# A change to a kernel

A Trainium2 kernel in Tile for eight cores. Each change is traced through the code before it is run; then its result is given, and at the end why.

## The inputs

From the reference program:

~~~python
D_MODEL = 2048
BATCH = 1
SEQ = 512
DEPTH = 1
CTX_LEN = 256
GRID_W = 64
N_DIR = 2
MIX_WIDTH = D_MODEL
GLA_HEADS = 4
GLA_WIDTH = MIX_WIDTH // 2
GLA_DV = GLA_WIDTH // GLA_HEADS
GLA_DK = GLA_DV // 2
GLA_LR = 16
GLA_NORMALIZER = 16.0
MLSTM_HEADS = 4
MLSTM_WIDTH = MIX_WIDTH - GLA_WIDTH
MLSTM_DV = MLSTM_WIDTH // MLSTM_HEADS
MLSTM_DK = MLSTM_DV // 2
CHUNK = 64
D_FF = 128 * ((8 * D_MODEL // 3 + 127) // 128)
CONV_K = 3
EPS = 1e-6
PROJ_SIZES = (GLA_HEADS * GLA_DK, GLA_HEADS * GLA_DK, GLA_WIDTH, GLA_WIDTH, GLA_LR,
              MLSTM_HEADS * MLSTM_DK, MLSTM_HEADS * MLSTM_DK, MLSTM_WIDTH, MLSTM_WIDTH,
              N_DIR * 2 * MLSTM_HEADS)
PROJ_WIDTH = sum(PROJ_SIZES)
PROJ_SPLITS = tuple(int(s) for s in np.cumsum(PROJ_SIZES)[:-1])
kernel_name = 'hymba_gla_mlstm_convffn_prefix_block'
_drawn_inputs = setup_float32
def setup_float32(seed: int = 0) -> dict:
    key = jax.random.key(0)
    ks = jax.random.split(key, 20)
    f32 = jnp.float32
    L = DEPTH
    def nrm(k, shape, s):
        return jax.random.normal(k, shape, f32) * s
    gate_base = jnp.array([0.0, 3.0], f32)[None, None, :, None]
    return {
        'x': nrm(ks[0], (BATCH, SEQ, D_MODEL), 1.0),
        'c': nrm(ks[1], (BATCH, D_MODEL), 1.0),
        'ctx': nrm(ks[2], (BATCH, CTX_LEN, D_MODEL), 1.0),
        'c_ctx': nrm(ks[3], (D_MODEL,), 1.0),
        'w_mod': nrm(ks[4], (L, D_MODEL, 6 * D_MODEL), D_MODEL ** -0.5),
        'b_mod': nrm(ks[5], (L, 6 * D_MODEL), 0.01),
        'g_norm1': 1.0 + nrm(ks[6], (L, D_MODEL), 0.05),
        'g_norm2': 1.0 + nrm(ks[7], (L, D_MODEL), 0.05),
        'w_in': nrm(ks[8], (L, D_MODEL, PROJ_WIDTH), D_MODEL ** -0.5),
        'gla_w_lr': nrm(ks[9], (L, N_DIR, GLA_LR, GLA_HEADS * GLA_DK), GLA_LR ** -0.5),
        'gla_b_lr': nrm(ks[10], (L, N_DIR, GLA_HEADS * GLA_DK), 0.1),
        'mlstm_b_gate': gate_base + nrm(ks[11], (L, N_DIR, 2, MLSTM_HEADS), 0.1),
        'gla_g_norm': 1.0 + nrm(ks[12], (L, GLA_DV), 0.05),
        'mlstm_g_norm': 1.0 + nrm(ks[13], (L, MLSTM_DV), 0.05),
        'w_out': nrm(ks[14], (L, MIX_WIDTH, D_MODEL), MIX_WIDTH ** -0.5),
        'w_up': nrm(ks[15], (L, D_MODEL, 2 * D_FF), D_MODEL ** -0.5),
        'conv_w': nrm(ks[16], (L, CONV_K, CONV_K, D_FF), 1.0 / CONV_K),
        'conv_b': nrm(ks[17], (L, D_FF), 0.01),
        'w_down': nrm(ks[18], (L, D_FF, D_MODEL), D_FF ** -0.5),
        'g_final': 1.0 + nrm(ks[19], (D_MODEL,), 0.05),
    }
def setup_float32(seed=0):
    import zlib
    import numpy as np
    out = dict(_drawn_inputs(seed))
    spreads = {}
    factors = {'b_mod': 2.802,
     'gla_b_lr': 2.848,
     'gla_g_norm': 3.113,
     'mlstm_g_norm': 4.485,
     'conv_b': 21.515}
    for name, (base, spread) in spreads.items():
        noise = np.random.default_rng([zlib.crc32(name.encode()), seed]).standard_normal(out[name].shape)
        drawn = base * np.exp(spread * noise) if base else spread * noise
        out[name] = __import__('jax').numpy.asarray(drawn.astype(out[name].dtype))
    for name, factor in factors.items():
        out[name] = (out[name] * factor).astype(out[name].dtype)
    return out
def setup_inputs():
    return {k: jnp.asarray(v).astype(jnp.bfloat16) for k, v in setup_float32(0).items()}
~~~

## The kernel

This version passes the check below. Parts that the changes do not touch are left out, as marked.

~~~python
from concourse import mybir
import concourse.bass as bass
import concourse.tile as tile
F32 = mybir.dt.float32
BF = mybir.dt.bfloat16
A = mybir.ActivationFunctionType
OP = mybir.AluOpType
X = mybir.AxisListType.X
G = [list(range(8))]
D = 2048
KT = 16
EPS = 1e-6
ALL = ("core_a", "core_b", "hbm")
def input_shard_spec():
    return {
        "w_out": (None, None, ALL),
        "w_down": (None, ALL, None),
    }
def kernel(tc, ins, outs):
    nc = tc.nc
    pid = nc.partition_id()
    kind = pid // 4
# ... lines 23 to 25 left out
    pool = es.enter_context(tc.tile_pool(name="p", bufs=1))
    pp = es.enter_context(tc.tile_pool(name="ps", bufs=8, space=bass.MemoryType.PSUM))
    def psum(dt=F32, name="bank"):
        return pp.tile([128, 512 if dt == F32 else 1024], dt, name=name, tag="b")
    DI = mybir.DependencyInfo(mybir.DependencyClass.Sync, mybir.DependencyReason.DATA)
    hist = []
    def after(i, j):
        tc.add_manual_dep(i.ins, j.ins.name, mybir.DependencyInfo(mybir.DependencyClass.NoSync, mybir.DependencyReason.DATA),
                          reason="order")
        return i
    class Seq:
        def __init__(self, e):
            self.e, self.on, self.last = e, False, None
        def __getattr__(self, n):
            f = getattr(self.e, n)
            def call(*a, **k):
                i = f(*a, **k)
                if self.on and hasattr(i, "ins"):
                    if self.last is not None:
                        after(i, self.last)
                    self.last = i
                return i
            return call
    V, S, P, T = Seq(nc.vector), Seq(nc.scalar), nc.gpsimd, Seq(nc.tensor)
    def in_order(*engs):
        for e in (V, S, T):
            e.on, e.last = e in engs, None
    def dma(out, in_, depth=3):
        i = nc.sync.dma_start(out=out, in_=in_)
        if len(hist) >= depth:
            tc.add_manual_dep(i.ins, hist[-depth].ins.name, DI, reason="pace")
        hist.append(i)
        return i
    ident = pool.tile([128, 128], BF, name="ident")
    V.memset(ident[:], 1.0)
    P.affine_select(out=ident[:], in_=ident[:], pattern=[[1, 128]], compare_op=OP.is_equal,
                    fill=0.0, base=0, channel_multiplier=-1)
    identf = pool.tile([128, 128], F32, name="identf")
    V.tensor_copy(identf[:], ident[:])
    onesf = pool.tile([128, 128], F32, name="onesf")
    V.memset(onesf[:], 1.0)
    ones = pool.tile([33, 128], BF, name="ones")
    V.memset(ones[:], 1.0)
    onecol = pool.tile([128, 1], BF, name="onecol")
    V.memset(onecol[:], 1.0)
    mhalf = pool.tile([128, 8], F32, name="mhalf")
    V.memset(mhalf[:], -0.5)
    m01, mbig = [], []
    for d in range(2):
        sgn = 1 if d == 0 else -1
        for lst, v0, v1, nm in ((m01, 1.0, 0.0, "m01"), (mbig, 0.0, 1e30, "mbig")):
            mk = pool.tile([128, 128], BF, name=f"{nm}{d}")
            P.memset(mk[:], v0)
            P.affine_select(out=mk[:], in_=mk[:], pattern=[[sgn, 128]], compare_op=OP.is_ge, fill=v1, base=0,
                            channel_multiplier=-sgn)
            lst.append(mk)
    sd = nc.scalar.dma_start
    def rows(ap, n):
        return ap.rearrange("(r q) -> r q", q=128)
# ... lines 85 to 87 left out
    cv = pool.tile([52, 128], BF, name="cv")
# ... lines 89 to 92 left out
    wm1 = [pool.tile([128, 8, 512], BF, name=f"wm1{j}", tag="g", bufs=4) for j in range(2)]
    for j in range(4):
        dma(out=wm1[j // 2][:, 4 * (j % 2):4 * (j % 2) + 4, :], in_=wmod[:, 4 * j:4 * j + 4, bass.ds(pid * 512, 512)])
    xs = pool.tile([128, 6, D], BF, name="xs", tag="x24")
    cr = ins["ctx"][0].rearrange("(t p) d -> p t d", p=128)
    xr = ins["x"][0].rearrange("(t p) d -> p t d", p=128)
    W = pool.tile([128, KT, 784], BF, name="W", tag="W")
# ... lines 100 to 106 left out
    n1 = pool.tile([18, 128], BF, name="n1")
    n2 = pool.tile([5, 256], BF, name="n2")
    gbn = pool.tile([128, 4], BF, name="gbn")
    wlr = pool.tile([32, 2, 128], BF, name="wlr")
    V.memset(wlr[:], 0.0)
    gnb = pool.tile([128, 2, 256], BF, name="gnb")
    cwn = pool.tile([10, 688], BF, name="cwn")
# ... lines 114 to 137 left out
    xo = pool.tile([128, 4, 256], BF, name="xo", tag="yT")
    dma(out=xo[:], in_=xr[:, :, bass.ds(pid * 256, 256)])
    wm2 = []
    for j in range(4):
        t_ = pool.tile([128, KT, 256], BF, name=f"wm2_{j}", tag="g", bufs=4)
        for i in range(2):
            dma(out=t_[:, 8 * i:8 * i + 8, :], in_=wmod[:, 8 * i:8 * i + 8, bass.ds(pid * 256 + (j + 2) * 2048, 256)])
        wm2.append(t_)
    wo = pool.tile([128, KT, 256], BF, name="wo")
    wor = ins["w_out"][0].rearrange("(k p) n -> p k n", p=128)
    for i in range(2):
        dma(out=wo[:, 8 * i:8 * i + 8, :], in_=wor[:, 8 * i:8 * i + 8, :])
    wus = [pool.tile([128, 8, 1376], BF, name="wu0", tag="x24"), pool.tile([128, 8, 1376], BF, name="wu1", tag="wu1")]
# ... lines 151 to 158 left out
    vt = pool.tile([128, 80], F32, name="vt")
    V.tensor_copy(vt[:, 0:52], pv[:, 0:52])
    th = pool.tile([128, 32], F32, name="th")
    S.activation(th[:], vt[:, 0:32], A.Tanh, scale=0.5)
    V.tensor_scalar(out=th[:], in0=th[:], scalar1=1.0, scalar2=0.5, op0=OP.add, op1=OP.mult)
    cact = pool.tile([128, KT, 2], BF, name="cact")
    V.tensor_tensor(out=cact[:].rearrange("p k s -> p s k"), in0=th[:].rearrange("p (s k) -> p s k", s=2),
                    in1=vt[:, 0:32].rearrange("p (s k) -> p s k", s=2), op=OP.mult)
    G1, BM1, GF, BM2, G2, GLB = 32, 48, 52, 68, 76, 78
    in_order(V, S, T)
    m1 = pool.tile([128, 4, 2], F32, name="m1")
# ... lines 170 to 174 left out
    V.tensor_tensor(out=m1[:], in0=pm[:, 0:8].rearrange("p (m s) -> p m s", s=2),
                    in1=vt[:, BM1:BM1 + 4].unsqueeze(2).broadcast_to([128, 4, 2]), op=OP.add)
    mg = pool.tile([128, 8, 8], F32, name="mg")
# ... lines 178 to 182 left out
    ssq = pool.tile([128, 7], F32, name="ssq")
    rs1 = pool.tile([128, 6], F32, name="rs1")
    def square(t):
        junk = pool.tile([128, D], BF, name="junk", tag="junk", bufs=1)
        if t == 4:
            V.tensor_tensor_reduce(out=junk[:], in0=xs[:, t, :], in1=xs[:, t, :], scale=1.0, scalar=0.0,
                                   op0=OP.mult, op1=OP.add, accum_out=ssq[:, t:t + 1])
            return
        n_ = D // 2 if t == 1 else D
        S.activation(junk[:, 0:n_], xs[:, t, 0:n_], A.Square, accum_out=ssq[:, t:t + 1])
        if t == 1:
            V.tensor_tensor_reduce(out=junk[:, n_:], in0=xs[:, t, n_:], in1=xs[:, t, n_:], scale=1.0, scalar=0.0,
                                   op0=OP.mult, op1=OP.add, accum_out=ssq[:, 6:7])
            V.tensor_tensor(out=ssq[:, 1:2], in0=ssq[:, 1:2], in1=ssq[:, 6:7], op=OP.add)
    def rstd(u):
        us = slice(2 * u, 2 * u + 2)
        V.tensor_scalar(out=ssq[:, us], in0=ssq[:, us], scalar1=1.0 / D, scalar2=EPS, op0=OP.mult, op1=OP.add)
        P.tensor_tensor(out=rs1[:, us], in0=ssq[:, us], in1=mhalf[:, 0:2], op=OP.pow)
    def scale(u):
        for t in (2 * u, 2 * u + 1):
            V.tensor_scalar(out=xs[:, t, :], in0=xs[:, t, :], scalar1=rs1[:, t:t + 1], scalar2=None, op0=OP.mult)
    square(0)
    square(1)
# ... lines 206 to 208 left out
    a1 = pool.tile([128, KT, 2], F32, name="a1")
    V.tensor_scalar(out=a1[:], in0=mgv[:, 1], scalar1=1.0, scalar2=None, op0=OP.add)
    V.tensor_tensor(out=a1[:], in0=a1[:], in1=vt[:, G1:G1 + 16].unsqueeze(2).broadcast_to([128, KT, 2]), op=OP.mult)
    sh1t = pool.tile([128, KT, 2], F32, name="sh1t")
    V.tensor_copy(sh1t[:], sh1)
    scale(0)
    hT = pool.tile([128, KT, 768], BF, name="hT", tag="hT")
    ws2 = pool.tile([128, KT, 112], BF, name="ws2", tag="ws2")
# ... lines 217 to 222 left out
    gb4 = pool.tile([128, 1], F32, name="gb4")
    P.memset(gb4[:], 0.0)
    qT = pool.tile([128, 512], BF, name="qT")
    kT = pool.tile([128, 768], BF, name="kT")
    sm = pool.tile([128, 768], F32, name="sm", tag="sm")
    va_ = pool.tile([128, 6, 260], BF, name="vaug", tag="va4")
    P.memset(va_[:, :, 256:257], 1.0)
    gth = pool.tile([128, 4, 256], BF, name="gth", tag="gth")
    def q_mm(pq, u):
        for k in range(KT):
            T.matmul(pq[:, 256 * u - 256:256 * u], lhsT=W[:, k, 0:128], rhs=hT[:, k, 256 * u:256 * u + 256], start=k == 0, stop=k == KT - 1)
    def q_out(pq, u):
        V.tensor_scalar(out=qT[:, 256 * u - 256:256 * u], in0=pq[:, 256 * u - 256:256 * u], scalar1=128.0 ** -0.5, scalar2=None, op0=OP.mult)
    def v_mm(pv_, tt, hf=None):
        hf = tt % 2 if hf is None else hf
        for k in range(KT):
            T.matmul(pv_[:, hf * 256:hf * 256 + 256], lhsT=hT[:, k, tt * 128:tt * 128 + 128], rhs=W[:, k, 256:512],
                     start=k == 0, stop=k == KT - 1)
    def v_out(j, pv_):
        return S.copy(va_[:, 2 * j:2 * j + 2, 0:256], pv_[:].rearrange("p (t f) -> p t f", t=2))
    xoT = pool.tile([128, 2, 512], BF, name="xoT")
    cvt = pool.tile([128, 60], F32, name="cvt")
    def vectors():
# ... lines 246 to 251 left out
        for f in range(6):
            n_ = 128 if f < 5 else 48
            T.transpose(pv2[0:n_, f * 10:f * 10 + 10], cwn[:, f * 128:f * 128 + n_], ident[0:10, 0:10])
        V.tensor_copy(cvt[:, 0:50], pv2[:, 0:50])
# ... lines 256 to 262 left out
        for m in range(2):
            V.tensor_copy(vt[:, BM2 + m:BM2 + 10:2], pv1[:, 18 + 6 * m:23 + 6 * m])
    def transposes(u, on_act, mid=None):
        s = 1 if u == 0 else 0
        cs = slice(256 * u, 256 * u + 256)
        for k4 in range(4):
            if k4 == 1 and mid is not None:
                mid()
            pt = psum(BF, "pt")
# ... lines 272 to 276 left out
            for kk in range(4):
                k = k4 * 4 + kk
                src = pt[:, kk * 256:kk * 256 + 256]
                if k4 in on_act:
                    S.activation(hT[:, k, cs], src, A.Identity, bias=sh1t[:, k, s:s + 1], scale=a1[:, k, s:s + 1])
                else:
                    V.tensor_scalar(out=hT[:, k, cs], in0=src, scalar1=a1[:, k, s:s + 1], scalar2=sh1t[:, k, s:s + 1],
                                    op0=OP.mult, op1=OP.add)
    def k_mm(u):
        pk = psum(F32, "pk")
        for k in range(KT):
            T.matmul(pk[:, 0:256], lhsT=W[:, k, 128:256], rhs=hT[:, k, 256 * u:256 * u + 256], start=k == 0, stop=k == KT - 1)
        return pk
    def k_out(u, pk):
        V.tensor_copy(kT[:, 256 * u:256 * u + 256], pk[:, 0:256])
    def s_mm(u):
        px = psum(F32, "px")
        for k in range(KT):
            T.matmul(px[0:97, 0:256], lhsT=ws2[:, k, 0:97], rhs=hT[:, k, 256 * u:256 * u + 256], start=k == 0, stop=k == KT - 1)
        return px
    def s_out(u, px):
        S.activation(sm[0:97, 256 * u:256 * u + 256], px[0:97, 0:256], A.Identity, bias=gb4[0:97, :])
# ... lines 299 to 305 left out
    for d in range(2):
        for g in range(2):
            r_ = 64 * g + 32 * d
            V.tensor_copy(gb4[r_:r_ + 1, :], gbn[r_:r_ + 1, 2 * d + g:2 * d + g + 1])
    scale(1)
    square(5)
    k_out(0, pk)
    s_out(0, px)
    transposes(1, (1, 3), lambda: rstd(2))
    pk = k_mm(1)
    scale(2)
    k_out(1, pk)
    transposes(2, (1, 3))
    px = s_mm(1)
    s_out(1, px)
    V.tensor_scalar(out=gnb[:], in0=gnb[:], scalar1=0.5, scalar2=None, op0=OP.mult)
    vectors()
    pk = k_mm(2)
    px = s_mm(2)
    sfx = pool.tile([1, 1], F32, name="sfx")
# ... lines 326 to 329 left out
    smb = pool.tile([32, 768], BF, name="smb", tag="junk", bufs=1)
    smbi = V.tensor_copy(smb[:], sm[0:32, :])
    def g_mm(pg_, t):
        for k in range(KT):
            T.matmul(pg_[:, (t % 2) * 256:(t % 2) * 256 + 256], lhsT=hT[:, k, t * 128 + 256:t * 128 + 384], rhs=W[:, k, 512:768],
                     start=k == 0, stop=k == KT - 1)
    def g_tanh(pg_, t, n=1):
        o_ = (t % 2) * 256
        S.activation(gth[:, t:t + n, :], pg_[:, o_:o_ + n * 256].rearrange("p (t f) -> p t f", t=n), A.Tanh, scale=0.5)
    m2 = pool.tile([128, 4, 2], F32, name="m2")
    gt2s = pool.tile([128, 2], F32, name="gt2s")
    def mod2_mm(js):
        pm2 = psum(F32, "pm2")
        for j in js:
            for m in range(2):
                for k in range(KT):
                    c0 = (j - js[0]) * 2 + m
                    T.matmul(pm2[:, c0:c0 + 1], lhsT=wm2[j][:, k, m * 128:m * 128 + 128], rhs=cact[:, k, 0:1],
                             start=k == 0, stop=k == KT - 1)
        return pm2
    def mod2_out(pm2, js):
        j = js[0]
        V.tensor_tensor(out=m2[:, j:j + 2, :], in0=pm2[:, 0:4].rearrange("p (j m) -> p j m", m=2),
                        in1=vt[:, BM2 + 2 * j:BM2 + 2 * j + 4].rearrange("p (j m) -> p j m", m=2), op=OP.add)
        if j == 2:
            V.tensor_copy(gt2s[:], m2[:, 3, :])
    y = pool.tile([128, 4, 256], BF, name="y")
    oss = pool.tile([128, 4], F32, name="oss")
    ors = pool.tile([128, 4], F32, name="ors")
    gate = pool.tile([128, 4, 256], BF, name="gate")
    yT = pool.tile([128, 2, 512], BF, name="yT", tag="yT")
    def rstd_half(hpool, hf, o_aps):
        hs = slice(2 * hf, 2 * hf + 2)
        for t in (2 * hf, 2 * hf + 1):
            jn = hpool.tile([128, 256], BF, name="ojunk", tag="ojunk", bufs=1)
            S.activation(jn[:], o_aps[t], A.Square, accum_out=oss[:, t:t + 1])
        V.tensor_scalar(out=oss[:, hs], in0=oss[:, hs], scalar1=1.0 / 256, scalar2=EPS, op0=OP.mult, op1=OP.add)
        if hf == 0:
            P.tensor_tensor(out=ors[:, hs], in0=oss[:, hs], in1=mhalf[:, 0:2], op=OP.pow)
        else:
            S.activation(ors[:, hs], oss[:, hs], A.Sqrt)
            V.reciprocal(ors[:, hs], ors[:, hs])
    def z_out(t, o_aps, ki):
        V.scalar_tensor_tensor(out=gate[:, t, :], in0=o_aps[t], scalar=ors[:, t:t + 1], in1=gnb[:, ki, :],
                               op0=OP.mult, op1=OP.mult)
    def y_T(ts):
        pyt = psum(BF, "pyt")
        n = len(ts) * 128
        for m in range(2):
            for t in ts:
                T.transpose(pyt[:, m * n + (t - ts[0]) * 128:m * n + (t - ts[0]) * 128 + 128],
                            y[:, t, m * 128:m * 128 + 128], ident[:])
        o_ = ts[0] % 2 * 128
        V.tensor_copy(yT[:, ts[0] // 2, :].rearrange("p (m f) -> p m f", m=2)[:, :, o_:o_ + n],
                      pyt[:, 0:2 * n].rearrange("p (m f) -> p m f", m=2))
    with tc.If(kind == 0) as cmp:
        hes = ExitStack()
        hpool = hes.enter_context(tc.tile_pool(name="hg", bufs=1))
        nb = hpool.tile([128, 2], F32, name="nb")
        V.tensor_scalar(out=nb[:], in0=vt[:, GLB:GLB + 2], scalar1=-1.0, scalar2=None, op0=OP.mult)
        qx, kx, kxn, e1, e2, em = [], [], [], [], [], []
        in_order(V, S, T)
        pda = psum(F32, "pda")
        pdb = [psum(F32, "pdb0"), psum(F32, "pdb1")]
        sps = [hpool.tile([128, 768], F32, name="sp", tag="sp", bufs=2) for _ in range(2)]
        regs = [(d, cs, o_) for d in range(2)
                for cs, o_ in ((slice(0, 256), pda[:, d * 256:d * 256 + 256]), (slice(256, 768), pdb[d][:]))]
        for d, cs, o_ in regs:
            T.matmul(o_, lhsT=wlr[:, d, :], rhs=smb[:, cs], start=True, stop=True)
        for d, cs, o_ in regs:
            S.activation(sps[d][:, cs], o_, A.Softplus, bias=nb[:, d:d + 1], scale=-1.0)
        pq = psum(F32, "pq")
        q_mm(pq, 1)
        q_mm(pq, 2)
        pvs = [psum(F32, "pvv") for _ in range(3)]
        for tt in range(6):
            v_mm(pvs[tt // 2], tt)
        for d in range(2):
            sp = sps[d]
            B = hpool.tile([128, 768], F32, name="B", tag="B", bufs=1)
            for cs in (slice(0, 256), slice(256, 768)):
                if d == 0:
                    i_, o_ = sp[:, cs], B[:, cs]
                else:
                    i_, o_ = sp[:, cs][:, ::-1], B[:, cs][:, ::-1]
                V.tensor_tensor_scan(o_, i_, i_, 0.0, op0=OP.add, op1=OP.bypass)
            B3 = B[:].rearrange("p (c t) -> p c t", t=128)
            sp3 = sp[:].rearrange("p (c t) -> p c t", t=128)
            ref = B3[:, :, 63:64]
            first, last = (0, 127) if d == 0 else (127, 0)
            Dd = hpool.tile([128, 6, 128], F32, name="Dd", tag="Dd", bufs=1)
            V.tensor_tensor(out=Dd[:], in0=B3, in1=ref.broadcast_to([128, 6, 128]), op=OP.subtract)
            e1d = hpool.tile([128, 6], F32, name="e1", tag="e1", bufs=2)
            e2d = hpool.tile([128, 6], F32, name="e2", tag="e2", bufs=2)
            S.activation(e1d[:], Dd[:, :, last], A.Exp, scale=-1.0 / 16)
            V.tensor_tensor(out=e2d[:], in0=Dd[:, :, first], in1=sp3[:, :, first], op=OP.subtract)
            V.tensor_scalar(out=sp3, in0=Dd[:], scalar1=43.0 * 16, scalar2=-43.0 * 16, op0=OP.min, op1=OP.max)
            xq = hpool.tile([128, 512], BF, name="xq", tag="xq", bufs=2)
            xk = hpool.tile([128, 768], BF, name="xk", tag="xk", bufs=2)
            S.activation(e2d[:], e2d[:], A.Exp, scale=1.0 / 16)
            S.activation(xk[:], sp[:], A.Exp, scale=1.0 / 16)
            S.activation(xq[:], sp[:, 256:768], A.Exp, scale=-1.0 / 16)
            qx.append(xq); kx.append(xk); e1.append(e1d); e2.append(e2d)
            if d == 0:
                q_out(pq, 1)
                q_out(pq, 2)
                v_out(0, pvs[0])
        for d in range(2):
            V.tensor_tensor(out=kx[d][:], in0=kx[d][:], in1=kT[:], op=OP.mult)
            V.tensor_tensor(out=qx[d][:], in0=qx[d][:], in1=qT[:], op=OP.mult)
        for d in range(2):
            emd = hpool.tile([128, 6], F32, name="em", tag="em", bufs=2)
            V.tensor_tensor(out=emd[:], in0=e1[d][:], in1=e2[d][:], op=OP.mult)
            em.append(emd)
        v_out(1, pvs[1])
        pns = []
        for d in range(2):
            pn = psum(BF, "pn")
            for c in range(6):
                T.transpose(pn[:, c * 128:c * 128 + 128], kx[d][:, c * 128:c * 128 + 128], ident[:])
            kn = hpool.tile([128, 768], BF, name="kn", tag="kn", bufs=2)
            S.copy(kn[:], pn[:, 0:768])
            kxn.append(kn)
        v_out(2, pvs[2])
        Sst = [None, None]
        order = [[0, 1, 2, 3, 4, 5], [1, 0, 5, 4, 3, 2]]
        sin = [dict(), dict()]
        def state_step(step):
            pus = []
            for d in range(2):
                c = order[d][step]
                pu = psum(F32, "pu")
                T.matmul(pu[:, 0:256], lhsT=kxn[d][:, c * 128:c * 128 + 128], rhs=va_[:, c, 0:256], start=True, stop=True)
                pus.append(pu)
            for d in range(2):
                c, pu = order[d][step], pus[d]
                Sn = hpool.tile([128, 256], F32, name="Sn", tag=f"Sn{d}", bufs=2)
                if Sst[d] is None:
                    V.tensor_scalar(out=Sn[:], in0=pu[:, 0:256], scalar1=e1[d][:, c:c + 1], scalar2=None, op0=OP.mult)
                else:
                    tmp = hpool.tile([128, 256], F32, name="Stmp", tag="Stmp", bufs=1)
                    S.activation(tmp[:], Sst[d][:], A.Copy, scale=em[d][:, c:c + 1])
                    V.scalar_tensor_tensor(out=Sn[:], in0=pu[:, 0:256], scalar=e1[d][:, c:c + 1], in1=tmp[:],
                                           op0=OP.mult, op1=OP.add)
                Sst[d] = Sn
                if step >= 1:
                    cn = order[d][step + 1]
                    sb_ = hpool.tile([128, 256], BF, name="Sb", tag=f"Sb{d}", bufs=4)
                    V.tensor_scalar(out=sb_[:], in0=Sn[:], scalar1=e2[d][:, cn:cn + 1], scalar2=None, op0=OP.mult)
                    sin[d][cn] = sb_
        am = []
        for d in range(2):
            ps_ = psum(F32, "psc")
            for c in range(4):
                T.matmul(ps_[:, c * 128:c * 128 + 128], lhsT=kx[d][:, 256 + c * 128:384 + c * 128],
                         rhs=qx[d][:, c * 128:c * 128 + 128], start=True, stop=True)
            a_ = hpool.tile([128, 512], BF, name=f"am{d}")
            V.tensor_tensor(out=a_[:].rearrange("p (c t) -> p c t", t=128),
                            in0=ps_[:].rearrange("p (c t) -> p c t", t=128),
                            in1=m01[d][:].unsqueeze(1).broadcast_to([128, 4, 128]), op=OP.mult)
            am.append(a_)
        state_step(0)
        pm2 = mod2_mm((0, 1))
        state_step(1)
        def gg_out(pg_, t, n=1):
            o_ = (t % 2) * 256
            V.scalar_tensor_tensor(out=y[:, t:t + n, :], in0=gth[:, t:t + n, :], scalar=1.0,
                                   in1=pg_[:, o_:o_ + n * 256].rearrange("p (t f) -> p t f", t=n), op0=OP.add, op1=OP.mult)
        def y_out(t, n=1):
            V.tensor_tensor(out=y[:, t:t + n, :], in0=y[:, t:t + n, :], in1=gate[:, t:t + n, :], op=OP.mult)
        state_step(2)
        mod2_out(pm2, (0, 1))
        pg0 = psum(F32, "pgg")
        g_mm(pg0, 0)
        state_step(3)
        g_mm(pg0, 1)
        g_tanh(pg0, 0, 2)
        state_step(4)
        pg1 = psum(F32, "pgg")
        g_mm(pg1, 2)
        gg_out(pg0, 0, 2)
        oacc = []
        for t in range(4):
            oacc.append(psum(F32, f"oacc{t}"))
            oa = oacc[t][:, 0:256]
            for d in range(2):
                T.matmul(oa, lhsT=am[d][:, t * 128:t * 128 + 128], rhs=va_[:, t + 2, 0:256], start=d == 0, stop=False)
            for d in range(2):
                T.matmul(oa, lhsT=qx[d][:, t * 128:t * 128 + 128], rhs=sin[d][t + 2][:], start=False, stop=d == 1)
        o_aps = [oacc[t][:, 0:256] for t in range(4)]
        rstd_half(hpool, 0, o_aps)
        pm2 = mod2_mm((2, 3))
        z_out(0, o_aps, 0)
        z_out(1, o_aps, 0)
        y_out(0, 2)
        rstd_half(hpool, 1, o_aps)
        y_T((0, 1))
        g_mm(pg1, 3)
        g_tanh(pg1, 2)
        z_out(2, o_aps, 0)
        gg_out(pg1, 2)
        y_out(2)
        z_out(3, o_aps, 0)
        g_tanh(pg1, 3)
        gg_out(pg1, 3)
        y_out(3)
        y_T((2,))
        y_T((3,))
        mod2_out(pm2, (2, 3))
        in_order()
        hes.close()
    with cmp.Else():
        hes = ExitStack()
        hpool = hes.enter_context(tc.tile_pool(name="hm", bufs=1))
        SP = hpool.tile([33, 768], F32, name="SP")
        I = hpool.tile([33, 768], F32, name="I")
        P.memset(SP[:], 0.0)
        P.memset(I[:], 0.0)
        in_order(V, S, T)
        S.activation(SP[0:1, :], sm[64:65, :], A.Softplus, scale=-1.0)
        V.tensor_copy(I[0:1, :], sm[0:1, :])
        for cs in (slice(0, 256), slice(256, 768)):
            S.activation(SP[32:33, cs], sm[96:97, cs][:, ::-1], A.Softplus, scale=-1.0)
            V.tensor_copy(I[32:33, cs], sm[32:33, cs][:, ::-1])
        S.activation(sfx[:], mhalf[0:1, 0:1], A.Exp)
        CS = hpool.tile([33, 768], F32, name="CS")
        pq = psum(F32, "pq")
        q_mm(pq, 1)
        q_mm(pq, 2)
        S.activation(qT[:], pq[:], A.Copy, scale=128.0 ** -0.5)
        V.tensor_tensor_scan(CS[:], SP[:], SP[:], 0.0, op0=OP.add, op1=OP.bypass)
        Gr = I
        V.tensor_tensor(out=Gr[:], in0=I[:], in1=CS[:], op=OP.add)
        S.copy(SP[0:1, :], Gr[0:1, :])
        Mxt = hpool.tile([128, 768], F32, name="Mx")
        Mx = Mxt[0:33, :]
        V.tensor_tensor_scan(Mx, Gr[:], Gr[:], 0.0, op0=OP.max, op1=OP.max)
        Mh = hpool.tile([33, 2, 512], BF, name="Mh")
        S.copy(Mh[:, 0, :], Mx[:, 256:768])
        En = hpool.tile([33, 512], F32, name="En", tag="dgt")
        V.tensor_tensor(out=En[:], in0=CS[:, 256:768], in1=Mx[:, 256:768], op=OP.subtract)
        V.tensor_tensor(out=Mh[:, 1, :], in0=Mx[:, 256:768], in1=Mh[:, 0, :], op=OP.subtract)
        st = hpool.tile([128, 6, 512], BF, name="st", tag="st")
        pss = []
        for c in range(6):
            pss.append(psum(F32, "pss"))
        pcv = psum(F32, "pcv")
        v_mm(pcv, 0)
        for c in range(6):
            T.matmul(pss[c][:], lhsT=kT[:, c * 128:c * 128 + 128], rhs=qT[:], start=True, stop=True)
# ... lines 580 to 587 left out
        col = hpool.tile([128, 32], F32, name="col")
        for c in range(10):
            src = SP[:, c * 128:c * 128 + 128] if c < 6 else CS[:, (c - 6) * 128:(c - 5) * 128]
            T.matmul(pcv[:, 256 + 2 * c:258 + 2 * c], lhsT=src, rhs=identf[0:33, 0:33:32], start=True, stop=True)
        V.tensor_copy(col[:, 0:20], pcv[:, 256:276])
        Mb = []
        for d in range(2):
            rp = slice(32 * d, 32 * d + 1)
            pb = psum(F32, f"pMb{d}")
            for j in range(2):
                r_ = Mh[rp, j, :]
                T.matmul(pb[:], lhsT=ones[rp, :], rhs=r_ if d == 0 else r_[:, ::-1], start=j == 0, stop=j == 1)
            Mb.append(pb)
        pvs = []
        for tt in range(1, 6):
            if tt % 2 == 1:
                pvs.append(psum(F32, "pvv"))
            v_mm(pvs[-1], tt, (tt + 1) % 2)
        def v1_out(j):
            n = 2 if j < 2 else 1
            S.copy(va_[:, 2 * j + 1:2 * j + 1 + n, 0:256],
                   pvs[j][:, 0:256 * n].rearrange("p (t f) -> p t f", t=n))
        def y_out(t, n=1):
            V.scalar_tensor_tensor(out=y[:, t:t + n, :], in0=gth[:, t:t + n, :], scalar=1.0, in1=gate[:, t:t + n, :],
                                   op0=OP.add, op1=OP.mult)
        PT, dges = [], []
        gc = lambda d, c: col[:, 2 * c + d:2 * c + d + 1]
        offs = lambda d, t: slice((t + 1) * 128, 512) if d == 0 else slice(0, t * 128)
        dgts = [hpool.tile([128, 512], F32, name="dgt", tag="dgt", bufs=1), Mxt[:, 0:512]]
        def dgt_(d):
            dgt = dgts[d]
            for t in range(4):
                ts_ = slice(t * 128, t * 128 + 128)
                V.scalar_tensor_tensor(out=dgt[:, ts_], in0=Mb[d][:, ts_], scalar=gc(d, t + 2), in1=mbig[d][:],
                                       op0=OP.subtract, op1=OP.max)
        def exps(d):
            E = hpool.tile([128, 6, 512], BF, name=f"E{d}")
            for c in range(2):
                S.activation(E[:, c, :], Mb[d][:], A.Exp, bias=gc(d, c), scale=-1.0)
            dge = hpool.tile([128, 512], BF, name="dge", tag="dge", bufs=1)
            S.activation(dge[:], dgts[d][:, 0:512], A.Exp, scale=-1.0)
            for t in range(4):
                off = offs(d, t)
                if off.stop > off.start:
                    S.activation(E[:, t + 2, off], Mb[d][:, off], A.Exp, bias=gc(d, t + 2), scale=-1.0)
            PT.append(E)
            dges.append(dge)
        def mults(d):
            E, dge = PT[d], dges[d]
            V.tensor_tensor(out=E[:, 0:2, :], in0=E[:, 0:2, :], in1=st[:, 0:2, :], op=OP.mult)
            for t in range(4):
                ts_ = slice(t * 128, t * 128 + 128)
                V.tensor_tensor(out=E[:, t + 2, ts_], in0=dge[:, ts_], in1=st[:, t + 2, ts_], op=OP.mult)
            for t in range(4):
                off = offs(d, t)
                if off.stop > off.start:
                    V.tensor_tensor(out=E[:, t + 2, off], in0=E[:, t + 2, off], in1=st[:, t + 2, off], op=OP.mult)
# ... lines 645 to 653 left out
        v1_out(2)
        cls = lambda d, t: [0, 1] + [2 + i for i in (range(0, t + 1) if d == 0 else range(t, 4))]
        rc = hpool.tile([128, 2, 4], F32, name="rc")
        h_ = hpool.tile([128, 4, 256], F32, name="h_", tag="st")
        o_aps = [h_[:, t, :] for t in range(4)]
        def denominators(ts):
            pden = psum(F32, "pden")
# ... lines 661 to 672 left out
        def heads(t):
            po = psum(F32, "po")
            for d in range(2):
                cl = cls(d, t)
                for n_, c in enumerate(cl):
                    T.matmul(po[:, d * 256:d * 256 + 256], lhsT=PT[d][:, c, t * 128:t * 128 + 128], rhs=va_[:, c, 0:256],
                             start=n_ == 0, stop=n_ == len(cl) - 1)
            S.activation(h_[:, t, :], po[:, 0:256], A.Copy, scale=rc[:, 0, t:t + 1])
            V.scalar_tensor_tensor(out=h_[:, t, :], in0=po[:, 256:512], scalar=rc[:, 1, t:t + 1], in1=h_[:, t, :],
                                   op0=OP.mult, op1=OP.add)
        denominators((0, 1))
        heads(0)
        heads(1)
        pg0, pg1 = psum(F32, "pgg"), psum(F32, "pgg")
        for t in range(2):
            g_mm(pg0, t)
        rstd_half(hpool, 0, o_aps)
        z_out(0, o_aps, 1)
        z_out(1, o_aps, 1)
        g_tanh(pg0, 0, 2)
        y_out(0, 2)
        denominators((2, 3))
        heads(2)
        y_T((0, 1))
        heads(3)
        pm2 = mod2_mm((0, 1))
        mod2_out(pm2, (0, 1))
        g_mm(pg1, 2)
        g_mm(pg1, 3)
        rstd_half(hpool, 1, o_aps)
        pm2 = mod2_mm((2, 3))
        z_out(2, o_aps, 1)
        z_out(3, o_aps, 1)
        for t in (2, 3):
            g_tanh(pg1, t)
            y_out(t)
        for t in (2, 3):
            y_T((t,))
        mod2_out(pm2, (2, 3))
        in_order()
        hes.close()
    fpool = es.enter_context(tc.tile_pool(name="ff", bufs=1, reuse_waits="tile"))
    gpt = []
    for i in range(6):
        g_ = fpool.tile([128, 10, 66], BF, name=f"gp{i}")
        gpt.append(g_)
    act = fpool.tile([128, 6, 512], BF, name="act")
    wt = pool.tile([128, KT, 112], BF, name="wt", tag="ws2")
    wd = pool.tile([128, 6, D], BF, name="wd", tag="hT")
    yg = [pool.tile([128, 8, 512], BF, name=f"yg{h}", tag="g", bufs=4) for h in range(2)]
    with tc.collective(replica_groups=G, shared_outs=[yg[0][:], yg[1][:]], sems=2, stream="s1") as cc:
# ... lines 724 to 727 left out
    gt2f = pool.tile([128, 8, 2], F32, name="gt2f")
# ... lines 729 to 733 left out
    a2 = pool.tile([128, 2], F32, name="a2")
    V.tensor_scalar(out=a2[:], in0=m2[:, 2, :], scalar1=1.0, scalar2=None, op0=OP.add)
    a2i = V.tensor_tensor(out=a2[:], in0=a2[:], in1=vt[:, G2:G2 + 2], op=OP.mult)
    PIECES = [(128 * p, 128, 16, 16 * p) for p in range(4)]
    sqs = pool.tile([128, 2, 2, 256], BF, name="sqs", tag="gth")
    x2s = pool.tile([128, 8, 2, 64], F32, name="x2s", tag="va4")
    x2r = pool.tile([128, 8, 2, 64], F32, name="x2r", tag="junk", bufs=1)
    pay = []
    in_order(T)
    for h in range(2):
        hs = slice(256 * h, 256 * h + 256)
        pyf = fpool.tile([128, 258], F32, name="payf", tag="pay", bufs=2)
# ... lines 746 to 748 left out
        x2c = fpool.tile([128, 512], F32, name="x2c", tag="f2", bufs=3)
        for m in range(2):
# ... lines 751 to 755 left out
            V.scalar_tensor_tensor(out=xc, in0=pm_, scalar=m2[:, 0, m:m + 1], in1=xoT[:, m, hs], op0=OP.mult, op1=OP.add)
            V.tensor_scalar(out=pyb[:, m, 0:256], in0=xc, scalar1=a2[:, m:m + 1], scalar2=None, op0=OP.mult)
            sqi = S.activation(sqs[:, h, m, :], xc, A.Square)
            for c in range(2):
                P.tensor_copy(x2s[:, :, m, h * 32 + c * 16:h * 32 + c * 16 + 16],
                              xc[:, c * 128:c * 128 + 128].rearrange("p (s i) -> p s i", s=8))
        pay.append(pyf)
    pq_ = psum(F32, "pssq")
    for t in range(4):
# ... lines 765 to 767 left out
    sqp = pool.tile([128, 4], F32, name="sqp")
    V.tensor_copy(sqp[:], pq_[:, 0:4])
    x2g = [pool.tile([128, 8, 258], F32, name=f"x2g{h}", tag="g", bufs=4) for h in range(2)]
# ... lines 771 to 776 left out
    sqg = pool.tile([128, 8, 4], F32, name="sqg")
# ... lines 778 to 796 left out
    def lw(f, k):
        if f < 5:
            return wus[k // 8][:, k % 8, f * 128:f * 128 + 128]
        if f == 5:
            return wt[:, k, :]
        return wus[k // 8][:, k % 8, 688 + (f - 6) * 128:688 + (f - 6) * 128 + 128]
    bu = pool.tile([128, 11], F32, name="bu")
    x2b = [x2g[h][:].bitcast(BF) for h in range(2)]
    def up_half(f, pu_, h):
        M = 112 if f == 5 else 128
        n = 257 if h == 0 else 256
        for k in range(KT):
            li = T.matmul(pu_[h][0:M, 0:n], lhsT=lw(f, k), rhs=x2b[h][:, k // 2, (k % 2) * 258:(k % 2) * 258 + n],
                          start=k == 0, stop=k == KT - 1)
        if h == 0:
            V.tensor_copy(bu[0:M, f:f + 1], pu_[0][0:M, 256:257])
        return li
    rb = pool.tile([128, 512], F32, name="rb", tag="sm")
    def rb_all():
        tot = pool.tile([128, 4], F32, name="tot")
        V.tensor_reduce(out=tot[:], in_=sqg[:].rearrange("p r t -> p t r"), axis=X, op=OP.add)
        V.tensor_scalar(out=tot[:], in0=tot[:], scalar1=1.0 / D, scalar2=EPS, op0=OP.mult, op1=OP.add)
        rs2 = pool.tile([128, 4], F32, name="rs2")
        P.tensor_tensor(out=rs2[:], in0=tot[:], in1=mhalf[:, 0:4], op=OP.pow)
        prb = psum(F32, "prb")
        for t in range(4):
            dgr = pool.tile([128, 128], F32, name="dgr", tag="dgr", bufs=4)
            V.tensor_scalar(out=dgr[:], in0=identf[:], scalar1=rs2[:, t:t + 1], scalar2=None, op0=OP.mult)
            T.matmul(prb[:, t * 128:t * 128 + 128], lhsT=onesf[:], rhs=dgr[:], start=True, stop=True)
        S.copy(rb[:], prb[:])
    up0 = None
    pre = {f: [None, None] for f in range(4)}
    for h in range(2):
        for f in range(4):
# ... lines 831 to 836 left out
    for k in range(6):
        i_ = dma(out=wd[:, k, :], in_=wdr[k * 128:k * 128 + 128, :]) if k < 5 else dma(out=wd[64:112, 5, :], in_=wdr[640:688, :])
        if k < 3:
            tc.add_manual_dep(i_.ins, up0.ins.name, DI, reason="after the exchange")
    def up(f):
        if f in pre:
            return pre[f]
        pu_ = []
        for h in range(2):
            pu_.append(psum(F32, f"pup{h}"))
            up_half(f, pu_, h)
        return pu_
    sls, tmps, prods, accs = [], [], [], []
    for gi in range(6):
        Mg = 48 if gi == 5 else 128
        M = 112 if gi == 5 else 128
        pg = up(gi)
        tmp = fpool.tile([128, 512], BF, name="utmp", tag="u2", bufs=2)
        for h in range(2):
            hs = slice(256 * h, 256 * h + 256)
            ti = V.tensor_tensor(out=tmp[0:Mg, hs], in0=pg[h][0:Mg, 0:256], in1=rb[0:Mg, hs], op=OP.mult)
            if gi == 5:
                ti = V.tensor_tensor(out=act[64:112, 5, hs], in0=pg[h][64:112, 0:256], in1=rb[64:112, hs], op=OP.mult)
        tmps.append(ti)
        gp = gpt[gi]
        S.activation(gp[0:Mg, 1:9, 1:65], tmp[0:Mg, :].rearrange("p (a b) -> p a b", b=64), A.Identity, bias=bu[0:Mg, gi:gi + 1])
        tap = lambda tp: gp[0:Mg, tp // 3:tp // 3 + 8, tp % 3:tp % 3 + 64]
        cwv = lambda tp: cvt[0:Mg, gi * 10 + tp:gi * 10 + tp + 1]
        prs = []
        for tp in range(3):
            pr = fpool.tile([128, 8, 64], BF, name="prod", tag="pr", bufs=4)
            pi = S.activation(pr[0:Mg], tap(tp), A.Copy, scale=cwv(tp))
            prs.append(pr)
        prods.append(pi)
        acc2 = fpool.tile([128, 8, 64], F32, name="acc2", tag="f3", bufs=1)
        P.tensor_tensor(out=acc2[0:Mg], in0=prs[0][0:Mg], in1=prs[1][0:Mg], op=OP.add)
        P.tensor_tensor(out=acc2[0:Mg], in0=acc2[0:Mg], in1=prs[2][0:Mg], op=OP.add)
        acc = fpool.tile([128, 8, 64], F32, name="acc", tag="f2", bufs=3)
        accs.append(V.tensor_scalar(out=acc[0:Mg], in0=tap(3), scalar1=cwv(3), scalar2=cwv(9), op0=OP.mult, op1=OP.add))
        for tp in range(4, 9):
            V.scalar_tensor_tensor(out=acc[0:Mg], in0=tap(tp), scalar=cwv(tp), in1=acc[0:Mg], op0=OP.mult, op1=OP.add)
        P.tensor_tensor(out=acc[0:Mg], in0=acc[0:Mg], in1=acc2[0:Mg], op=OP.add)
        po_ = 64 if gi == 5 else 0
        sl = fpool.tile([128, 512], BF, name="sl", tag="sl", bufs=6)
        si = S.activation(sl[po_:po_ + Mg, :], acc[0:Mg].rearrange("p a b -> p (a b)"), A.Silu)
        sls.append((sl, si))
    for gi in range(5):
        after(accs[gi], tmps[gi + 1])
# ... lines 885 to 890 left out
        V.scalar_tensor_tensor(out=act[:, gi, :], in0=act[:, gi, :], scalar=bu[:, 6 + gi:7 + gi], in1=sls[gi][0][:], op0=OP.add, op1=OP.mult)
# ... lines 892 to 897 left out
    for w in (16,):
        mblk = fpool.tile([128, w], F32, name=f"mblk{w}")
        V.tensor_reduce(out=mblk[:], in_=identf[:].rearrange("p (i o) -> p i o", i=w), axis=X, op=OP.add)
        mrep = pool.tile([128, w, 128 // w], F32, name=f"mrep{w}", tag="dgr", bufs=4)
        V.tensor_copy(mrep[:], mblk[:].unsqueeze(2).broadcast_to([128, w, 128 // w]))
        mreps[w] = mrep[:].rearrange("p i h -> p (i h)")
    finall = pool.tile([128, 8192], BF, name="finall", tag="W")
    rcvs, fins, ots = {}, {}, {}
    def down(p_):
        t0, n, w, off = PIECES[p_]
        part = pool.tile([128, 8, 16 * w], BF, name="part", tag="g", bufs=4)
        rcv = pool.tile([128, 8, 16 * w], BF, name="rcv", tag="g", bufs=4)
        pvw = part[:].rearrange("p s (o i) -> p o s i", i=w)
        g = 512 // n
        KO = (0, 1, 2, 3, 5, 4)
        def mm(dst, o, ks):
            for k in ks:
                li = T.matmul(dst, lhsT=wd[:, k, o * 128:o * 128 + 128], rhs=act[:, k, t0:t0 + n],
                              start=k == KO[0], stop=k == KO[-1])
            return li
        def evac(o, src, b):
            src_ = src.rearrange("p (s i) -> p s i", s=8)
            if b % 2 == 0:
                V.tensor_scalar(out=pvw[:, o], in0=src_, scalar1=gt2f[:, o // 2, o % 2:o % 2 + 1], scalar2=None, op0=OP.mult)
            else:
                S.activation(pvw[:, o], src_, A.Copy, scale=gt2f[:, o // 2, o % 2:o % 2 + 1])
        early = 4 if p_ == 0 else 0
        pds = [psum(F32, "pdn")[:, 0:n] for _ in range(early)]
        for o in range(early):
# ... lines 927 to 942 left out
    def finish(p_):
        rcv = rcvs[p_]
        t0, n, w, off = PIECES[p_]
        OH, Q = 128 // w, 16 * w // 128
# ... lines 947 to 949 left out
        x3 = fpool.tile([128, 16, w], F32, name="x3", tag="f2", bufs=3)
        V.tensor_tensor(out=x3[:], in0=ps3[:, 0:16 * w].rearrange("p (o i) -> p o i", i=w),
                        in1=x2r[:, :, :, off:off + w].rearrange("p r m i -> p (r m) i"), op=OP.add)
        sq3 = fpool.tile([128, Q, w, OH], BF, name="sq3", tag="sl", bufs=6)
        x3v = x3[:].rearrange("p (h q) i -> p q i h", q=Q)
        S.activation(sq3[:], x3v, A.Square)
        x3g = fpool.tile([128, Q, w, OH], BF, name="x3g", tag="sl", bufs=6)
        V.tensor_tensor(out=x3g[:], in0=x3v, in1=gfv.rearrange("p (h q) -> p q h", q=Q).unsqueeze(2).broadcast_to([128, Q, w, OH]),
                        op=OP.mult)
# ... lines 959 to 962 left out
        pt3 = fpool.tile([128, 1], F32, name="pt3", tag="pt3", bufs=2)
# ... lines 964 to 967 left out
        tot3 = fpool.tile([128, 1], F32, name="tot3", tag="tot3", bufs=2)
        V.tensor_scalar(out=tot3[:], in0=pr3[:, 0:1], scalar1=1.0 / D, scalar2=EPS, op0=OP.mult, op1=OP.add)
        rs3 = fpool.tile([128, 1], F32, name="rs3", tag="rs3", bufs=2)
        P.tensor_tensor(out=rs3[:], in0=tot3[:], in1=mhalf[:, 0:1], op=OP.pow)
# ... lines 972 to 974 left out
        ot = fpool.tile([128, Q * 128], BF, name="ot", tag="sl", bufs=6)
        ots[p_] = V.tensor_scalar(out=ot[:], in0=pf[:, 0:Q * 128], scalar1=rs3[:], scalar2=None, op0=OP.mult)
        yield
        fin = finall[:, 128 * off:128 * off + 8 * Q * 128].rearrange("p (r f) -> p r f", r=8)
# ... lines 979 to 983 left out
    def store(p_, dep=None):
        t0, n, w, off = PIECES[p_]
        ov = outs_d[t0:t0 + n, :].rearrange("(s i) (h f) -> (i h) s f", s=8, h=128 // w)
        i_ = nc.sync.dma_start(out=ov, in_=fins[p_])
        if dep is not None:
            tc.add_manual_dep(i_.ins, dep.ins.name, DI, reason="after the newer piece")
    def run(gen, n=99):
        for _ in range(n):
            if next(gen, "end") == "end":
                break
# ... lines 994 to 1011 left out
~~~

## The check

Each version is built for the chip and then run in the instruction-level simulator with its race detector on. The run must end, and the outputs must be finite and agree with the reference within bounds. A version can fail by a data race, a semaphore race, a deadlock, NaN or inf, wrong values, a read of memory that it has not written, or a refusal by the build. The simulator fills memory that was never written with NaN and refuses most reads of bytes that still belong to an earlier tile. Tile gives a tile its slot at its first write; tiles of one tag take their slots in the order in which the code first writes them, while other ready work may be reordered; a deadlock over slots is found when the kernel is built.

## Change 1, to the kernel above

~~~diff
--- before.py
+++ after.py
@@ -402,7 +402,7 @@
         q_mm(pq, 1)
         q_mm(pq, 2)
         pvs = [psum(F32, "pvv") for _ in range(3)]
-        for tt in range(6):
+        for tt in range(4):
             v_mm(pvs[tt // 2], tt)
         for d in range(2):
             sp = sps[d]
@@ -441,7 +441,6 @@
             emd = hpool.tile([128, 6], F32, name="em", tag="em", bufs=2)
             V.tensor_tensor(out=emd[:], in0=e1[d][:], in1=e2[d][:], op=OP.mult)
             em.append(emd)
-        v_out(1, pvs[1])
         pns = []
         for d in range(2):
             pn = psum(BF, "pn")
@@ -450,33 +449,32 @@
             kn = hpool.tile([128, 768], BF, name="kn", tag="kn", bufs=2)
             S.copy(kn[:], pn[:, 0:768])
             kxn.append(kn)
-        v_out(2, pvs[2])
+        v_out(1, pvs[1])
         Sst = [None, None]
         order = [[0, 1, 2, 3, 4, 5], [1, 0, 5, 4, 3, 2]]
         sin = [dict(), dict()]
         def state_step(step):
-            pus = []
+            eus = []
             for d in range(2):
                 c = order[d][step]
                 pu = psum(F32, "pu")
                 T.matmul(pu[:, 0:256], lhsT=kxn[d][:, c * 128:c * 128 + 128], rhs=va_[:, c, 0:256], start=True, stop=True)
-                pus.append(pu)
+                eu = hpool.tile([128, 256], F32, name="eu", tag="eu", bufs=6)
+                S.activation(eu[:], pu[:, 0:256], A.Copy, scale=e1[d][:, c:c + 1])
+                eus.append(eu)
             for d in range(2):
-                c, pu = order[d][step], pus[d]
+                c = order[d][step]
+                if Sst[d] is None:
+                    Sst[d] = eus[d]
+                    continue
                 Sn = hpool.tile([128, 256], F32, name="Sn", tag=f"Sn{d}", bufs=2)
-                if Sst[d] is None:
-                    V.tensor_scalar(out=Sn[:], in0=pu[:, 0:256], scalar1=e1[d][:, c:c + 1], scalar2=None, op0=OP.mult)
-                else:
-                    tmp = hpool.tile([128, 256], F32, name="Stmp", tag="Stmp", bufs=1)
-                    S.activation(tmp[:], Sst[d][:], A.Copy, scale=em[d][:, c:c + 1])
-                    V.scalar_tensor_tensor(out=Sn[:], in0=pu[:, 0:256], scalar=e1[d][:, c:c + 1], in1=tmp[:],
-                                           op0=OP.mult, op1=OP.add)
+                V.scalar_tensor_tensor(out=Sn[:], in0=Sst[d][:], scalar=em[d][:, c:c + 1], in1=eus[d][:],
+                                       op0=OP.mult, op1=OP.add)
                 Sst[d] = Sn
-                if step >= 1:
-                    cn = order[d][step + 1]
-                    sb_ = hpool.tile([128, 256], BF, name="Sb", tag=f"Sb{d}", bufs=4)
-                    V.tensor_scalar(out=sb_[:], in0=Sn[:], scalar1=e2[d][:, cn:cn + 1], scalar2=None, op0=OP.mult)
-                    sin[d][cn] = sb_
+                cn = order[d][step + 1]
+                sb_ = hpool.tile([128, 256], BF, name="Sb", tag=f"Sb{d}", bufs=4)
+                P.tensor_scalar(out=sb_[:], in0=Sn[:], scalar1=e2[d][:, cn:cn + 1], scalar2=None, op0=OP.mult)
+                sin[d][cn] = sb_
         am = []
         for d in range(2):
             ps_ = psum(F32, "psc")
@@ -488,53 +486,57 @@
                             in0=ps_[:].rearrange("p (c t) -> p c t", t=128),
                             in1=m01[d][:].unsqueeze(1).broadcast_to([128, 4, 128]), op=OP.mult)
             am.append(a_)
+        v_mm(pvs[2], 4)
         state_step(0)
+        state_step(1)
+        v_mm(pvs[2], 5)
+        v_out(2, pvs[2])
+        for step in range(2, 5):
+            state_step(step)
         pm2 = mod2_mm((0, 1))
-        state_step(1)
         def gg_out(pg_, t, n=1):
             o_ = (t % 2) * 256
             V.scalar_tensor_tensor(out=y[:, t:t + n, :], in0=gth[:, t:t + n, :], scalar=1.0,
                                    in1=pg_[:, o_:o_ + n * 256].rearrange("p (t f) -> p t f", t=n), op0=OP.add, op1=OP.mult)
         def y_out(t, n=1):
             V.tensor_tensor(out=y[:, t:t + n, :], in0=y[:, t:t + n, :], in1=gate[:, t:t + n, :], op=OP.mult)
-        state_step(2)
-        mod2_out(pm2, (0, 1))
-        pg0 = psum(F32, "pgg")
-        g_mm(pg0, 0)
-        state_step(3)
-        g_mm(pg0, 1)
-        g_tanh(pg0, 0, 2)
-        state_step(4)
-        pg1 = psum(F32, "pgg")
-        g_mm(pg1, 2)
-        gg_out(pg0, 0, 2)
         oacc = []
-        for t in range(4):
+        def o_mm(t):
             oacc.append(psum(F32, f"oacc{t}"))
             oa = oacc[t][:, 0:256]
             for d in range(2):
                 T.matmul(oa, lhsT=am[d][:, t * 128:t * 128 + 128], rhs=va_[:, t + 2, 0:256], start=d == 0, stop=False)
             for d in range(2):
                 T.matmul(oa, lhsT=qx[d][:, t * 128:t * 128 + 128], rhs=sin[d][t + 2][:], start=False, stop=d == 1)
+        o_mm(0)
+        o_mm(1)
+        mod2_out(pm2, (0, 1))
+        pg0 = psum(F32, "pgg")
+        g_mm(pg0, 0)
+        g_mm(pg0, 1)
+        o_mm(2)
+        o_mm(3)
         o_aps = [oacc[t][:, 0:256] for t in range(4)]
         rstd_half(hpool, 0, o_aps)
-        pm2 = mod2_mm((2, 3))
         z_out(0, o_aps, 0)
         z_out(1, o_aps, 0)
+        g_tanh(pg0, 0, 2)
+        gg_out(pg0, 0, 2)
         y_out(0, 2)
-        rstd_half(hpool, 1, o_aps)
+        pg1 = psum(F32, "pgg")
+        g_mm(pg1, 2)
         y_T((0, 1))
         g_mm(pg1, 3)
-        g_tanh(pg1, 2)
+        rstd_half(hpool, 1, o_aps)
         z_out(2, o_aps, 0)
-        gg_out(pg1, 2)
-        y_out(2)
         z_out(3, o_aps, 0)
-        g_tanh(pg1, 3)
-        gg_out(pg1, 3)
-        y_out(3)
+        for t in (2, 3):
+            g_tanh(pg1, t)
+            gg_out(pg1, t)
+            y_out(t)
         y_T((2,))
         y_T((3,))
+        pm2 = mod2_mm((2, 3))
         mod2_out(pm2, (2, 3))
         in_order()
         hes.close()
@@ -686,6 +688,7 @@
         pg0, pg1 = psum(F32, "pgg"), psum(F32, "pgg")
         for t in range(2):
             g_mm(pg0, t)
+        pm2 = mod2_mm((0, 1))
         rstd_half(hpool, 0, o_aps)
         z_out(0, o_aps, 1)
         z_out(1, o_aps, 1)
@@ -695,12 +698,10 @@
         heads(2)
         y_T((0, 1))
         heads(3)
-        pm2 = mod2_mm((0, 1))
         mod2_out(pm2, (0, 1))
         g_mm(pg1, 2)
         g_mm(pg1, 3)
         rstd_half(hpool, 1, o_aps)
-        pm2 = mod2_mm((2, 3))
         z_out(2, o_aps, 1)
         z_out(3, o_aps, 1)
         for t in (2, 3):
@@ -708,6 +709,7 @@
             y_out(t)
         for t in (2, 3):
             y_T((t,))
+        pm2 = mod2_mm((2, 3))
         mod2_out(pm2, (2, 3))
         in_order()
         hes.close()
~~~

### Trace

1. The hunks, in order.
 - GLA `v_mm` loop: 4 trips instead of 6, so `pvs[2]` (PSUM tag "b") is first written later.
 - `v_out(1, ...)` moves behind the `kn` copies, and the old `v_out(2, ...)` goes.
 - `state_step`: new SBUF tag `eu` (`[128, 256]` F32, bufs=6). `Stmp` goes. `Sb` is now written by GpSimd. Step 0 hands `eus[d]` over as the state.
 - `v_mm(pvs[2], 4)`, the state steps, `v_mm(pvs[2], 5)`, `v_out(2)` and `mod2_mm((0, 1))` are resequenced.
 - `o_mm`, `pg0`, `pg1`, `rstd_half` and the second `mod2_mm` are resequenced.
 - mLSTM branch: both `mod2_mm` calls move.

2. Does the recurrence keep its value? Before, Sn = pu·e1[c] + Sst·em[c], with Sn = pu·e1 at step 0. Now `eu` = pu·e1[c], and `V.scalar_tensor_tensor` computes Sst·em[c] + eu. At step 0, `Sst[d] = eus[d]`. At step 1, c is 1 for d=0 and 0 for d=1; at step 4, c is 4 and 3. The formula is the same throughout.

3. Are all `sin` entries made? Steps 1 to 4 give cn = 2, 3, 4, 5 for d=0 and 5, 4, 3, 2 for d=1. `o_mm(t)` reads `sin[d][t + 2]`, keys 2 to 5. Each `Sb{d}` tag has 4 slots for 4 tiles, so none is overwritten.

4. Is each `va_` chunk written before its matmul? Steps 0 and 1 read chunks 0 and 1, from `v_out(0)`. Step 2 reads chunk 2 (`v_out(1)`, before any step) and chunk 5. Chunk 5 comes from `v_out(2, pvs[2])`, which stands ahead of `for step in range(2, 5)`. The ones column 256 is not read here.

5. Can the late start flag of `v_mm(pvs[2], 5)` spoil tile 4? Both use one bank, at columns 0:256 and 256:512. The Trainium skill (PSUM) says `first_mm` clears bits, not data. Tile 4's 16-matmul group has closed by then, so its data stays.

6. Can `eu` deadlock? Ten tiles pass through 6 slots. The seventh, step 3 d=0, needs step 0's d=0 tile, whose last reader is the V instruction of step 1. That instruction needs only step 1's `eu`, earlier on ScalarE. The ninth needs step 1's tile, read by V at step 1. `Sn{d}` has 2 slots: step 3 waits for `Sb` of step 1 on GpSimd and for V at step 2, both earlier. There is no cycle.

7. Is the GpSimd instruction legal? `P.tensor_scalar` reads `Sn` and `e2[d]`, both F32 in SBUF, and writes BF in SBUF. No PSUM operand appears. The PSUM read moved to `S.activation(eu[:], pu[:, 0:256], A.Copy, scale=e1...)`, the same form as the former `Stmp` instruction.

8. PSUM slots in GLA, by first write: pda, pdb0, pdb1, pq, pv0, pv1, pn0, pn1, psc0, psc1, pv2, ten pu, pm2, oacc0, oacc1, pg0, oacc2, oacc3, pg1, three pyt, a second pm2. psc0 is the ninth and takes a bank freed by the Softplus reads. Each pu is freed by its `eu`. From the first pm2 to the first pyt, at most pm2, four oacc, pg0, pg1 and pyt are live: eight. pm2's reader follows step 4 on V and precedes everything waiting on oacc. pyt needs `y_out(0, 2)`, which follows `g_tanh(pg0, 0, 2)`; both `pg0` matmuls are earlier on T. It closes.

9. Later GLA order: `gg_out` writes `y` before `y_out` multiplies it by `gate`, and `z_out` writes `gate` before that, for both halves. `g_mm(pg1, 3)` comes before the first read of `pg1`, so no read meets a write in that bank.

10. mLSTM: `pm2` is held from after `pg0` to `mod2_out` behind `heads(3)`. Between them come pden, two po and one pyt, all evacuated by earlier V or S instructions. The bank count stays below eight. `m2` is still written by both `mod2_out` calls before the branch ends.

11. Does SBUF still hold it? `eu` adds 6 × 1024 = 6144 bytes per partition and `Stmp` returns 1024: +5120. Pool `hg`, padded to 32 bytes: nb 32, sp 6144, B 3072, Dd 3072, e1/e2/em 192, xq 2048, xk 3072, kn 3072, Sn 4096, eu 6144, Sb 4096, am 2048, ojunk 512. That is 37600; it was 32480.

12. Pool `p`, printed tiles.
 - Constants through `cv`: 2880; g 4 × 8256 = 33024; x24 24576; W 25088.
 - n1 to cwn 3712; yT 2048; wo 8192; wu1 22016; vt through rs1 928; junk 4096; a1 and sh1t 256.
 - hT 24576; ws2 3584; gb4, qT, kT and sm 5664; va4 4096; gth 2048; xoT 2048; cvt 256.
 - sfx, m2, gt2s 96; y 2048; oss and ors 64; gate 2048.
 - gt2f, a2, sqp, sqg, bu, tot, rs2 384; dgr 2048.

 The sum is 175776 bytes. Tiles in left-out lines can only add to it.

13. Against the limit: the Trainium skill (SBUF) gives 224 KiB less 16 KiB of scratch, about 208 KiB or 212992 bytes. Before, the largest printed sibling was `ff`: gp 8064, act 6144, pay 2112, f2 6144, u2 2048, pr 4096, f3 2048, sl 6144, small 256, in all 37056. 175776 + 37056 = 212832 fits by 160 bytes, and the old `hg` fitted at 208256. Now 175776 + 37600 = 213376, which is 384 bytes over. The skill's "about" leaves a few hundred bytes of doubt, as does whether `p` is counted whole while `hg` is open.

14. Weighing: dataflow, banks, slots and operand rules close. The one open item is the 384-byte excess from `eu` at bufs=6, which would be met at build. The margin is thin, but the printed sum lies on the wrong side. The forecast is a refusal for space.

Verdict before the run: the build refuses it (chance of passing: 45 in 100).

### Result

The version was refused by the build.

~~~text
ValueError: Not enough space for pool "hg" with 36.71875 kb per partition, max_allocated=0 in MemoryType.SB. There was 36.25 kb per partition left
Pool allocated at kernel.py:450
~~~

## Trying a fix

Steps 11 and 13 found this: their 37600 bytes for `hg` are the message's 36.71875 kb. The 36.25 kb left are 37120 bytes, so 480 are missing. The new tag `eu` with `bufs=6` brings this about; dropping one of its 1024-byte slots suffices.

~~~diff
--- before.py
+++ after.py
@@ -460,5 +460,5 @@
                 pu = psum(F32, "pu")
                 T.matmul(pu[:, 0:256], lhsT=kxn[d][:, c * 128:c * 128 + 128], rhs=va_[:, c, 0:256], start=True, stop=True)
-                eu = hpool.tile([128, 256], F32, name="eu", tag="eu", bufs=6)
+                eu = hpool.tile([128, 256], F32, name="eu", tag="eu", bufs=5)
                 S.activation(eu[:], pu[:, 0:256], A.Copy, scale=e1[d][:, c:c + 1])
                 eus.append(eu)
~~~

`hg` falls to 36576 bytes, 544 under the 37120 left. With five slots, step 2's d=1 tile takes step 0's d=0 slot, last read by V in step 1; every later tile likewise waits only for a read that stands earlier in the code, so no cycle arises. The risk is a second fault hidden by the refusal, in the moved PSUM tiles or the GpSimd `Sb` write. Both traced clean, which makes a pass likely. Chance of passing: 84 in 100.

The patched version passed the check.

The pass confirms that one slot less fits and that five serve the ten `eu` tiles; the patched version was not run on a chip. The patch cures the fault for the check and keeps the change. It gives up some run-ahead: step 2's d=1 copy must wait for step 1's d=0 update. The moved PSUM tiles and the GpSimd `Sb` write passed with the whole, and no run tested them alone.

## Why change 1 failed

The builder reserves a pool with all slots of every tag, and a pool opened inside another gets only what the open ones leave. No reordering of instructions changes that sum. The rule and the limit come from the build's message; the tile sizes come from the code. Before the change, `Stmp` had one slot and `hg` took 32480 bytes, which left 4640 bytes of room.

On a chip. The build refuses this version, so no program exists and nothing reaches a chip.

The trace in hindsight. The forecast was right. Steps 11 and 13 decided it, and 37600 for `hg` is exact.

Step 12 is false in "vt through rs1 928": the tiles are 320 + 128 + 64 + 32 + 256 + 32 + 32 = 864, so "The sum is 175776 bytes" should be 175712.

Step 13 inherits this. By the message the excess is 480, not "384 bytes over", and `ff` at 37056 would have 64 bytes below 37120, not "fits by 160 bytes". Step 14 repeats "384-byte excess".

The result settles that `p` counts against `hg` and which side the margin falls on. Step 10 rested partly on `denominators`, which is partly left out; the patched version passed with the mLSTM moves in place.

To carry over. When a change adds a tag with several slots to a pool that opens inside another, add slot bytes times `bufs` for every tag that the pool then has, and compare with what the enclosing pool leaves; with little room, one slot can decide the build.
